# A change to a kernel

A Trainium2 kernel in Tile for eight cores. Each change is traced through the code before it is run; then its result is given, and at the end why.

## The inputs

From the reference program:

~~~python
D_MODEL = 1024
BATCH = 1
SEQ = 256
DEPTH = 2
N_MIXERS = 4
D_FF = 2816
BLOCK = 128
LN_EPS = 1e-5
RMS_EPS = 1e-6
NEG = -1e30
SWA_HEADS = 16
SWA_KV_HEADS = 4
SWA_HEAD_DIM = 64
SWA_WINDOW = 128
MLA_HEADS = 16
MLA_Q_LORA = 768
MLA_KV_LORA = 256
MLA_NOPE = 64
MLA_ROPE = 32
MLA_V = 64
ROPE_THETA = 10000.0
DSA_HEADS = 16
DSA_KV_HEADS = 4
DSA_HEAD_DIM = 64
IDX_HEADS = 8
IDX_DIM = 64
IDX_TOPK = 256
SB_HEADS = 16
SB_HEAD_DIM = 64
ALPHA = (2.0 * DEPTH) ** 0.25
BETA = (8.0 * DEPTH) ** -0.25
kernel_name = "interleaved_hybrid_swa_mla_dsa_stickbreak_macaron"
_drawn_inputs = setup_float32
def setup_float32(seed: int = 0) -> dict:
    key = jax.random.key(0)
    ks = iter(jax.random.split(key, 32))
    def dense(shape, fan_in, scale=1.0):
        return jax.random.normal(next(ks), shape, jnp.float32) * (scale * fan_in ** -0.5)
    def gain(shape):
        return 1.0 + 0.02 * jax.random.normal(next(ks), shape, jnp.float32)
    nA, nB, nC, nD = (_n_layers_of(m) for m in range(N_MIXERS))
    D = D_MODEL
    a_in = (SWA_HEADS + 2 * SWA_KV_HEADS) * SWA_HEAD_DIM
    b_in = MLA_Q_LORA + MLA_KV_LORA + MLA_ROPE
    c_in = (DSA_HEADS + 2 * DSA_KV_HEADS) * DSA_HEAD_DIM + IDX_HEADS * IDX_DIM + IDX_DIM + IDX_HEADS
    d_in = 3 * SB_HEADS * SB_HEAD_DIM
    return {
        "x": jax.random.normal(next(ks), (BATCH, SEQ, D), jnp.float32),
        "ffn1_w_gu": dense((DEPTH, D, 2 * D_FF), D),
        "ffn1_w_down": dense((DEPTH, D_FF, D), D_FF, BETA),
        "ffn2_w_gu": dense((DEPTH, D, 2 * D_FF), D),
        "ffn2_w_down": dense((DEPTH, D_FF, D), D_FF, BETA),
        "ln_g": gain((DEPTH, 3, D)),
        "ln_b": 0.02 * jax.random.normal(next(ks), (DEPTH, 3, D), jnp.float32),
        "a_w_in": dense((nA, D, a_in), D),
        "a_sinks": jax.random.normal(next(ks), (nA, SWA_HEADS), jnp.float32),
        "a_w_o": dense((nA, SWA_HEADS * SWA_HEAD_DIM, D), SWA_HEADS * SWA_HEAD_DIM, BETA),
        "b_w_in": dense((nB, D, b_in), D),
        "b_q_norm": gain((nB, MLA_Q_LORA)),
        "b_w_uq": dense((nB, MLA_Q_LORA, MLA_HEADS * (MLA_NOPE + MLA_ROPE)), MLA_Q_LORA),
        "b_kv_norm": gain((nB, MLA_KV_LORA)),
        "b_w_ukv": dense((nB, MLA_KV_LORA, MLA_HEADS * (MLA_NOPE + MLA_V)), MLA_KV_LORA),
        "b_w_o": dense((nB, MLA_HEADS * MLA_V, D), MLA_HEADS * MLA_V, BETA),
        "c_w_in": dense((nC, D, c_in), D),
        "c_w_o": dense((nC, DSA_HEADS * DSA_HEAD_DIM, D), DSA_HEADS * DSA_HEAD_DIM, BETA),
        "d_w_in": dense((nD, D, d_in), D),
        "d_w_o": dense((nD, SB_HEADS * SB_HEAD_DIM, D), SB_HEADS * SB_HEAD_DIM, BETA),
    }
def setup_float32(seed=0):
    import zlib
    import numpy as np
    out = dict(_drawn_inputs(seed))
    spreads = {}
    factors = {'a_sinks': 4.178, 'b_q_norm': 8.0, 'b_kv_norm': 8.0}
    for name, (base, spread) in spreads.items():
        noise = np.random.default_rng([zlib.crc32(name.encode()), seed]).standard_normal(out[name].shape)
        drawn = base * np.exp(spread * noise) if base else spread * noise
        out[name] = __import__('jax').numpy.asarray(drawn.astype(out[name].dtype))
    for name, factor in factors.items():
        out[name] = (out[name] * factor).astype(out[name].dtype)
    return out
def setup_inputs():
    return {k: jnp.asarray(v).astype(jnp.bfloat16) for k, v in setup_float32(0).items()}
~~~

## The kernel

This version passes the check below.

~~~python
import numpy as np
import concourse.bass as bass
from concourse import mybir
BF = mybir.dt.bfloat16
F32 = mybir.dt.float32
I32 = mybir.dt.int32
ALU = mybir.AluOpType
ACT = mybir.ActivationFunctionType
CORES = ("core_a", "core_b", "hbm")
ALPHA = (2.0 * 2) ** 0.25
LN_EPS = 1e-5
RMS_EPS = 1e-6
NEG = -1e30
FS = 352
KT = 8
def input_shard_spec():
    return {
        "ffn1_w_down": (None, CORES, None),
        "ffn2_w_down": (None, CORES, None),
        "a_sinks": (None, CORES),
        "a_w_o": (None, CORES, None),
        "b_w_uq": (None, None, CORES),
        "b_w_ukv": (None, None, CORES),
        "b_w_o": (None, CORES, None),
    }
def _tables():
    f = np.float32
    import ml_dtypes
    b16 = ml_dtypes.bfloat16
    slopes = np.array([2.0 ** (-8.0 * (i + 1) / 16) for i in range(16)], f)
    qi = np.arange(128)[:, None]
    kj = np.arange(256)[None, :]
    dist = qi + 128 - kj
    ok = (dist >= 0) & (dist < 128)
    bias = np.where(ok[None], -slopes[:, None, None] * dist[None].astype(f), f(NEG)).astype(f)
    bias = bias.reshape(8, 2, 128, 256).transpose(0, 2, 1, 3).copy()
    causal = np.where(dist >= 0, f(0), f(NEG)).astype(f)
    sel = np.zeros((8, 128, 16), f)
    for r in range(8):
        sel[r, 16 * r + np.arange(16), np.arange(16)] = 1
    mask = np.zeros((128, 2, 16), f)
    for p in range(128):
        mask[p, 0, p % 16] = 0.25
        mask[p, 1, p % 16] = 1.0
    bfc = np.concatenate([np.eye(128, dtype=f), mask.reshape(128, 32), np.zeros((128, 128), f)], 1)
    for i in range(32):
        bfc[i, 160 + 64 + i] = 1
        bfc[i, 160 + 96 + i] = 1
        bfc[32 + i, 160 + 64 + i] = 1
        bfc[32 + i, 160 + 96 + i] = 1
    pos = np.arange(256, dtype=f)
    inv = (10000.0 ** (-np.arange(0, 32, 2, dtype=f) / f(32))).astype(f)
    ang = pos[:, None] * inv[None]
    cos, sin = np.cos(ang).astype(f), np.sin(ang).astype(f)
    sc = f(96.0 ** -0.5)
    cs = np.full((128, 256), sc, f)
    cs[64:80] = cs[80:96] = cos.T * sc
    cs[96:112] = -sin.T * sc
    cs[112:128] = sin.T * sc
    kr = np.zeros((8, 32, 2, 2, 16), f)
    for r in range(8):
        for h in range(2):
            t = 128 * h + 16 * r + np.arange(16)
            kr[r, 0:16, 0, h] = kr[r, 16:32, 0, h] = cos[t].T
            kr[r, 0:16, 1, h] = -sin[t].T
            kr[r, 16:32, 1, h] = sin[t].T
    fc = np.concatenate([cs, causal], 1)
    return dict(bias=bias.reshape(8 * 128, 512), sel=sel.reshape(8 * 128, 16).astype(b16), bfc=bfc.astype(b16),
                fc=fc, kr=kr.reshape(8 * 32, 64))
def kernel(tc, ins, outs):
    nc = tc.nc
    out = outs[0]
    G = [list(range(8))]
    T = {k: nc.inline_tensor(v, name="tab_" + k) for k, v in _tables().items()}
    pid = nc.sync.partition_id()
    from contextlib import ExitStack
    with ExitStack() as es:
        wp = es.enter_context(tc.sbuf_pool(name="wts", bufs=1))
        ex = es.enter_context(tc.sbuf_pool(name="exch", bufs=1))
        wk = es.enter_context(tc.sbuf_pool(name="work", bufs=2))
        ps = es.enter_context(tc.psum_pool(name="ps", bufs=1))
        def pst(shape, tag, bufs, dt=F32):
            return ps.tile(shape, dt, tag=tag, name=tag, bufs=bufs)
        def wt(shape, name, dt=BF):
            return wp.tile(shape, dt, name=name)
        xs = wt([128, 2, 1024], "xs")
        bfc = wt([128, 288], "bfc")
        ident = bfc[:, 0:128]
        mask = [bfc[:, 128:144], bfc[:, 144:160]]
        emap = bfc[0:64, 160:288]
        selt = wt([128, 16], "selt")
        vecs = wt([104, 128], "vecs")
        gu = [wt([128, KT, 2, FS], f"gu{i}") for i in range(4)]
        dn = [wt([128, 3, 1024], f"dn{i}") for i in range(4)]
        aq = wt([128, KT, 128], "aq")
        ak = wt([128, KT, 2, 64], "ak")
        av = wt([128, KT, 64], "av")
        awo = wt([128, 1024], "awo")
        biasA = wt([128, 2, 256], "biasA", F32)
        sinkb = wt([128, 2], "sinkb")
        fc = wt([128, 512], "fc", F32)
        cs, causal = fc[:, 0:256], fc[:, 256:512]
        krt = wt([32, 2, 2, 16], "krt", F32)
        bw = wt([128, KT, 1088], "bw")
        uqs = wt([128, 6, 192], "uqs")
        ukvs = wt([128, 2, 256], "ukvs")
        bwo = wt([128, 1024], "bwo")
        gate = [None]
        def ld(o, i, eng=None):
            d = (eng or nc.sync).dma_start(out=o, in_=i)
            if gate[0] is not None:
                tc.add_manual_dep(d.ins, gate[0].ins.name, mybir.DependencyInfo(mybir.DependencyClass.Sync, mybir.DependencyReason.DATA), reason="paced load")
        def kp(ap):
            return ap.rearrange("(k p) f -> p k f", p=128)
        def gu_piece(i, c, n):
            l, src = i // 2, ins[("ffn1", "ffn2")[i % 2] + "_w_gu"]
            st = KT // n
            for g in range(2):
                ld(gu[i][:, c * st:(c + 1) * st, g, :], kp(src[l, c * st * 128:(c + 1) * st * 128, bass.ds(pid * FS + g * 8 * FS, FS)]))
        def dn_piece(i, m):
            l, src = i // 2, ins[("ffn1", "ffn2")[i % 2] + "_w_down"]
            M = 128 if m < 2 else 96
            ld(dn[i][0:M, m, :], src[l, 128 * m:128 * m + M, :])
        def L(f, *a):
            return lambda: f(*a)
        kvh = nc.sync.snap(pid // 2)
        aw = ins["a_w_in"]
        loads = {
            "aq": lambda: ld(aq[:], kp(aw[0, :, bass.ds(pid * 128, 128)])),
            "ak": lambda: ld(ak[:, :, 0, :], kp(aw[0, :, bass.ds(kvh * 64 + 1024, 64)])),
            "av": lambda: ld(av[:], kp(aw[0, :, bass.ds(kvh * 64 + 1280, 64)])),
            "awo": lambda: ld(awo[:], ins["a_w_o"][0, :, :]),
            "bias": lambda: ld(biasA[:].rearrange("p h k -> p (h k)"), T["bias"][bass.ds(pid * 128, 128), :]),
            "fc": lambda: ld(fc[:], T["fc"][:, :]),
            "krt": lambda: ld(krt[:].rearrange("p a b c -> p (a b c)"), T["kr"][bass.ds(pid * 32, 32), :]),
            "uq": lambda: ld(uqs[:], kp(ins["b_w_uq"][0, :, :])),
            "ukv": lambda: ld(ukvs[:], kp(ins["b_w_ukv"][0, :, :])),
            "bwo": lambda: ld(bwo[:], ins["b_w_o"][0, :, :]),
        }
        for k in range(KT):
            loads[f"bw{k}"] = L(lambda k: ld(bw[:, k, 0:1056], ins["b_w_in"][0, 128 * k:128 * k + 128, :]), k)
        for i in range(4):
            for c in range(4):
                loads[f"gu{i}.{c}"] = L(gu_piece, i, c, 4)
            for m in range(3):
                loads[f"dn{i}.{m}"] = L(dn_piece, i, m)
        rx2 = [[ex.tile([128, 1024], BF, name=f"rx{s}_{h}") for h in range(2)] for s in range(2)]
        rx = [rx2[s % 2] for s in range(6)]
        agA = [[ex.tile([128, 8, 8, 16], BF, name=f"ag{s}_{h}") for h in range(2)] for s in range(2)]
        agM = [ex.tile([128, 8, 11, 16], BF, name=f"agm_{h}") for h in range(2)]
        ag = [agA[0], agA[1], agA[0], agM, agA[1]]
        fin = [ex.tile([128, 1024], BF, name=f"fin{h}") for h in range(2)]
        pay = []
        for h in range(2):
            p = ex.tile([128, 11, 16], BF, name=f"pay{h}")
            nc.gpsimd.memset(p[:], 0.0)
            pay.append(p)
        onesd = wt([128, 128], "onesd")
        nc.gpsimd.memset(onesd[:], 1.0 / 1024)
        warm = wt([128, 512], "warm")
        nc.vector.memset(warm[:], 0.0)
        ones = wt([128, 128], "ones")
        nc.gpsimd.memset(ones[:], 1.0)
        alphaI = wt([128, 128], "alphaI", F32)
        alltiles = [t[:] for row in [*rx2, *agA, agM, fin] for t in row]
        cc = es.enter_context(tc.collective(replica_groups=G, shared_outs=alltiles, sems=24))
        sem_i = [0]
        def send(dst, src, **pat):
            s = cc.sems[sem_i[0]]
            sem_i[0] += 1
            inc = cc.remote_dma_broadcast_einops(dst[:], src[:], remote_sem=s, **pat)
            cc.wait_inc(s, inc, acquire=[dst[:]])
        for h in range(2):
            ld(xs[:, h, :], ins["x"][0, 128 * h:128 * h + 128, :])
        ld(bfc[:], T["bfc"][:, :], nc.scalar)
        gu_piece(0, 0, 4)
        ld(selt[:], T["sel"][bass.ds(pid * 128, 128), :])
        for c in range(1, 4):
            gu_piece(0, c, 4)
        for m in range(3):
            dn_piece(0, m)
        vT = wt([128, 104], "vT", F32)
        nsink = wt([128, 2], "nsink", F32)
        uq = wt([128, 6, 2, 128], "uq")
        uqv = uqs[:].rearrange("p k (h f) -> p k h f", h=2)
        wkn = wt([128, 2, 2, 128], "wkn")
        ukv4 = ukvs[:].rearrange("p k (h f) -> p k h f", h=2)
        def load_vecs():
            for k, lo, n in (("ln_g", 0, 48), ("ln_b", 48, 48), ("b_q_norm", 96, 6), ("b_kv_norm", 102, 2)):
                v = ins[k][:, :, :] if n == 48 else ins[k][:, :]
                ld(vecs[lo:lo + n, :], v.flatten().rearrange("(a p) -> a p", p=128))
            ld(sinkb[:], ins["a_sinks"][0:1, :].broadcast_to([128, 2]))
        def prep_vecs():
            vps = pst([128, 104], "g", 4, BF)
            nc.tensor.transpose(vps[:], vecs[:], ident[0:104, 0:104])
            nc.scalar.copy(vT[:], vps[:])
            nc.gpsimd.tensor_scalar(nsink[:], sinkb[:], -1.0, None, ALU.mult)
        def prep_swa():
            nc.gpsimd.tensor_copy(ak[:, :, 1, :], ak[:, :, 0, :])
        def prep_mla():
            nc.gpsimd.memset(wkn[:], 0.0)
            nc.gpsimd.tensor_copy(bw[:, :, 1056:1072], bw[:, :, 1040:1056])
            nc.gpsimd.tensor_copy(bw[:, :, 1072:1088], bw[:, :, 1024:1040])
            nc.gpsimd.tensor_copy(wkn[:, :, :, 0:64], ukv4[:, :, :, 0:64])
            nc.gpsimd.tensor_copy(uq[:, :, :, 96:112], uqv[:, :, :, 80:96])
            nc.gpsimd.tensor_copy(uq[:, :, :, 112:128], uqv[:, :, :, 64:80])
            nc.gpsimd.tensor_copy(uq[:, :, :, 0:96], uqv)
        res = [None, None]
        xT = [wt([128, KT, 128], f"xT{h}") for h in range(2)]
        def prologue(h):
            tp = [pst([128, 4, 128], "d", 2, BF) for _ in range(2)]
            for k in range(KT):
                nc.tensor.transpose(tp[k // 4][:, k % 4, :], xs[:, h, 128 * k:128 * k + 128], ident)
            nc.vector.tensor_copy(xT[h][:, 0:4, :], tp[0][:])
            nc.scalar.copy(xT[h][:, 4:8, :], tp[1][:])
        def own_residual(h):
            rp = pst([128, KT, 16], "y", 2)
            for k in range(KT):
                nc.tensor.matmul(rp[:, k, :], lhsT=xs[:, h, 128 * k:128 * k + 128], rhs=selt[:], start=True, stop=True)
            r = wk.tile([128, KT, 16], F32, name=f"res{h}")
            nc.scalar.copy(r[:], rp[:])
            res[h] = r
        first = [None]
        def mm(*a, **k):
            i = nc.tensor.matmul(*a, **k)
            if first[0] is None:
                first[0] = i
            return i
        def partial_out(s, h, pd):
            sb = wk.tile([128, 1024], BF, name=f"part{h}", bufs=1)
            nc.vector.tensor_copy(sb[:, 0:512], pd[0][:])
            nc.scalar.copy(sb[:, 512:1024], pd[1][:])
            residual(h)
            send(rx[s][h], sb, rearrange="R (S a) f -> S (R a) f")
        MS = [128, 128, 96]
        def act_gate(g, m):
            M = MS[m]
            th = wk.tile([128, 128], F32, name="th", bufs=3)
            nc.scalar.activation(th[0:M, :], g, ACT.Tanh, scale=0.5)
            w = wk.tile([128, 128], F32, name="w", bufs=3)
            nc.vector.scalar_tensor_tensor(w[0:M, :], th[0:M, :], 1.0, g, ALU.add, ALU.mult)
            return w
        def act_up(w, u, m):
            ht = wk.tile([128, 128], BF, name="ht", bufs=6)
            nc.vector.tensor_tensor(ht[0:MS[m], :], w[0:MS[m], :], u, ALU.mult)
            return ht
        def ffn(i, s, h, x, k_outer=False):
            hts = []
            def wgu(k, e, m):
                return gu[i][:, k, e, 128 * m:128 * m + MS[m]]
            if k_outer:
                gs = [pst([128, 2, 128], "g", 4) for _ in range(3)]
                for k in range(KT):
                    for m in range(3):
                        for e in range(2):
                            mm(gs[m][0:MS[m], e, :], lhsT=wgu(k, e, m), rhs=x(k), start=(k == 0 and e == 0), stop=(k == KT - 1 and e == 1))
                for m in range(3):
                    w = act_gate(gs[m][0:MS[m], 0, :], m)
                    hts.append(act_up(w, gs[m][0:MS[m], 1, :], m))
                yield
            else:
                for m in range(3):
                    g, u = [pst([128, 128], "g", 4) for _ in range(2)]
                    for k in range(KT):
                        mm(g[0:MS[m], :], lhsT=wgu(k, 0, m), rhs=x(k), start=(k == 0), stop=(k == KT - 1))
                    w = act_gate(g[0:MS[m], :], m)
                    for k in range(KT):
                        mm(u[0:MS[m], :], lhsT=wgu(k, 1, m), rhs=x(k), start=(k == 0), stop=(k == KT - 1))
                    hts.append(act_up(w, u[0:MS[m], :], m))
                    yield
            pd = [pst([128, 512], "d", 2) for _ in range(2)]
            for ms in ((0, 1), (2,)):
                for n in range(2):
                    for m in ms:
                        mm(pd[n][:], lhsT=hts[m][0:MS[m], :], rhs=dn[i][0:MS[m], m, 512 * n:512 * n + 512], start=(m == 0), stop=(m == 2))
            partial_out(s, h, pd)
            yield
        def rsqrt(v, n, between=()):
            between = list(between)
            def t(tag):
                return wk.tile([128, n], F32, name=f"{tag}{n}", bufs=4)
            y, a, b, d, r = [t("nr_" + c) for c in "yabdr"]
            nc.vector.tensor_scalar(y[:].bitcast(I32), v[:].bitcast(I32), -0.5, 1596981248.0, ALU.mult, ALU.add)
            if between:
                between.pop(0)()
            nc.vector.scalar_tensor_tensor(a[:], y[:], 0.668156087398529, y[:], ALU.mult, ALU.mult)
            if between:
                between.pop(0)()
            nc.vector.tensor_tensor(b[:], a[:], v[:], ALU.mult)
            nc.vector.scalar_tensor_tensor(d[:], b[:], -2.078683976856639, b[:], ALU.add, ALU.mult)
            nc.vector.scalar_tensor_tensor(r[:], d[:], 1.9424988349539405, y[:], ALU.add, ALU.mult)
            return r
        ypt = [None, None]
        def residual(h):
            ypt[h] = pst([128, 10, 16], "y", 2)[:]
            mm(ypt[h][:, 0:KT, :].rearrange("p k a -> p (k a)"), lhsT=alphaI[:], rhs=res[h][:].rearrange("p k a -> p (k a)"), start=True, stop=False, skip_group_check=True)
        def reduce_partials(s, h, mk):
            yp = ypt[h]
            for k in range(KT):
                mm(yp[:, k, :], lhsT=rx[s][h][:, 128 * k:128 * k + 128], rhs=mk, start=False, stop=(k == KT - 1), skip_group_check=True)
            yy = wk.tile([128, KT, 2, 16], BF, name="yy")
            nc.vector.tensor_copy(yy[:, :, 0, :], yp[:, 0:KT, :])
            nc.scalar.activation(yy[:, :, 1, :], yp[:, 0:KT, :], ACT.Square)
            return yp, yy
        def normalize(h, yp, yy, li):
            st = yp[:, KT:KT + 2, :]
            for k in range(KT):
                mm(st, lhsT=onesd[:], rhs=yy[:, k, :, :], start=(k == 0), stop=(k == KT - 1))
            msq = wk.tile([128, 16], F32, name="msq")
            nc.scalar.activation(msq[:], st[:, 0, :], ACT.Square)
            mu = wk.tile([128, 1, 16], F32, name="mu")
            nc.scalar.copy(mu[:, 0, :], st[:, 0, :])
            v = wk.tile([128, 16], F32, name="v")
            nc.vector.scalar_tensor_tensor(v[:], st[:, 1, :], LN_EPS, msq[:], ALU.add, ALU.subtract)
            cen = wk.tile([128, KT, 16], F32, name="cen")
            cg = wk.tile([128, KT, 16], F32, name="cg")
            gv = vT[:, 8 * li:8 * li + 8].unsqueeze(2).broadcast_to([128, KT, 16])
            bv = vT[:, 48 + 8 * li:56 + 8 * li].unsqueeze(2).broadcast_to([128, KT, 16])
            rstd = rsqrt(v, 16, (lambda: nc.vector.tensor_tensor(cen[:], yp[:, 0:KT, :], mu[:].broadcast_to([128, KT, 16]), ALU.subtract),
                                 lambda: nc.vector.tensor_tensor(cg[:], cen[:], gv, ALU.mult)))
            xn = wk.tile([128, KT, 16], F32, name="xn")
            nc.vector.tensor_tensor(xn[:], cg[:], rstd[:].unsqueeze(1).broadcast_to([128, KT, 16]), ALU.mult)
            return xn, bv
        def norm_send(s, h, mk, li):
            yp, yy = reduce_partials(s, h, mk)
            yield
            xn, bv = normalize(h, yp, yy, li)
            xb = wk.tile([128, KT, 16], BF, name="xb")
            nc.vector.tensor_tensor(xb[:], xn[:], bv, ALU.add)
            send(ag[s][h], xb, repeat="R p k a -> S p R k a")
            r = wk.tile([128, KT, 16], F32, name=f"res{h}")
            nc.gpsimd.tensor_tensor(r[:], xn[:], bv, ALU.add)
            res[h] = r
            yield
        def norm_mla(s, h, mk, li):
            yp, yy = reduce_partials(s, h, mk)
            yield
            xn, bv = normalize(h, yp, yy, li)
            r = wk.tile([128, KT, 16], F32, name=f"res{h}")
            nc.vector.tensor_tensor(r[:], xn[:], bv, ALU.add)
            res[h] = r
            xo = wk.tile([128, KT, 2, 16], BF, name="xo")
            nc.vector.tensor_copy(xo[:, :, 0, :], r[:])
            nc.vector.tensor_tensor(xo[:, :, 1, :], r[:], xo[:, :, 0, :], ALU.subtract)
            yield
            cp = pst([128, 10, 2, 16], "g", 4)
            for t in range(10):
                c0, M = (128 * t, 128) if t < 8 else (1024 + 32 * (t - 8), 32)
                for k in range(KT):
                    mm(cp[0:M, t], lhsT=bw[:, k, c0:c0 + M], rhs=xo[:, k], start=(k == 0), stop=(k == KT - 1))
            cl = wk.tile([128, 10, 16], F32, name="cl")
            nc.scalar.copy(cl[:, 0:8], cp[:, 0:8, 1, :])
            nc.scalar.copy(cl[0:32, 8:10], cp[0:32, 8:10, 1, :])
            c = wk.tile([128, 10, 16], F32, name="c")
            nc.vector.tensor_tensor(c[:, 0:8], cl[:, 0:8], cp[:, 0:8, 0, :], ALU.add)
            sq = wk.tile([128, KT, 16], BF, name="sq")
            nc.vector.tensor_tensor(sq[:], c[:, 0:8], c[:, 0:8], ALU.mult)
            cgm = wk.tile([128, KT, 16], F32, name="cgm")
            nc.gpsimd.tensor_tensor(cgm[:], c[:, 0:8], vT[:, 96:104].unsqueeze(2).broadcast_to([128, KT, 16]), ALU.mult)
            nc.vector.tensor_tensor(c[0:32, 8:10], cl[0:32, 8:10], cp[0:32, 8:10, 0, :], ALU.add)
            yield
            sp = pst([128, 2, 16], "g", 4)
            for t in range(6):
                mm(sp[:, 0, :], lhsT=ones[:], rhs=sq[:, t, :], start=(t == 0), stop=(t == 5))
            for t in range(6, 8):
                mm(sp[:, 1, :], lhsT=ones[:], rhs=sq[:, t, :], start=(t == 6), stop=(t == 7))
            hr = wk.tile([128, 32], F32, name="hr")
            nc.vector.tensor_scalar(hr[:, 0:16], sp[:, 0, :], 1.0 / 768, RMS_EPS, ALU.mult, ALU.add)
            nc.vector.tensor_scalar(hr[:, 16:32], sp[:, 1, :], 1.0 / 256, RMS_EPS, ALU.mult, ALU.add)
            kr = wk.tile([32, 3, 16], F32, name="kr")
            nc.gpsimd.tensor_tensor(kr[:, 0:2], c[0:32, 8:10], krt[:, :, h, :], ALU.mult)
            nc.gpsimd.tensor_tensor(kr[:, 2], kr[:, 0], kr[:, 1], ALU.add)
            nc.gpsimd.tensor_copy(pay[h][0:32, 10, :], kr[:, 2])
            klo = wk.tile([32, 16], F32, name="klo")
            nc.gpsimd.tensor_tensor(klo[:], kr[:, 2], pay[h][0:32, 10, :], ALU.subtract)
            nc.gpsimd.tensor_copy(pay[h][32:64, 10, :], klo[:])
            rr = rsqrt(hr, 32)
            ckf = wk.tile([128, 2, 16], F32, name="ckf")
            nc.vector.tensor_tensor(ckf[:], cgm[:, 6:8], rr[:, 16:32].unsqueeze(1).broadcast_to([128, 2, 16]), ALU.mult)
            nc.scalar.copy(pay[h][:, 6:8], ckf[:])
            nc.vector.tensor_tensor(pay[h][:, 0:6], cgm[:, 0:6], rr[:, 0:16].unsqueeze(1).broadcast_to([128, 6, 16]), ALU.mult)
            nc.vector.tensor_tensor(pay[h][:, 8:10], ckf[:], pay[h][:, 6:8], ALU.subtract)
            send(ag[s][h], pay[h], repeat="R p k a -> S p R k a")
            yield
        def softmax_pv(h, S, bias, init, V, wo, s, sink):
            nk = h + 1
            P = wk.tile([128, 2, 256], BF, name="P")
            for hd in range(2):
                sb = wk.tile([128, 256], F32, name="sb", bufs=4)
                nm = wk.tile([128, 1], F32, name="nm", bufs=4)
                nc.vector.tensor_tensor_reduce(sb[:, 0:128 * nk], S[hd][:, 0:128 * nk], bias(hd), -1.0, init(hd), ALU.add, ALU.min, nm[:])
                sm = wk.tile([128, 1], F32, name="sm", bufs=4)
                pu = wk.tile([128, 256], BF, name="pu", bufs=4)
                nc.scalar.activation(pu[:, 0:128 * nk], sb[:, 0:128 * nk], ACT.Exp, bias=nm[:], scale=-1.0, accum_out=sm[:])
                if sink:
                    se = wk.tile([128, 1], F32, name="se", bufs=4)
                    nc.scalar.activation(se[:], nsink[:, hd:hd + 1], ACT.Exp, bias=nm[:], scale=-1.0)
                    nc.vector.tensor_tensor(sm[:], sm[:], se[:], ALU.add)
                rc = wk.tile([128, 1], F32, name="rc", bufs=4)
                nc.vector.reciprocal(rc[:], sm[:])
                nc.vector.tensor_scalar(P[:, hd, 0:128 * nk], pu[:, 0:128 * nk], rc[:], None, ALU.mult)
            yield
            pt = [pst([128, nk, 128], "g", 4, BF) for _ in range(2)]
            pts = wk.tile([128, 2, 2, 128], BF, name="pts")
            for hd in range(2):
                for kb in range(nk):
                    nc.tensor.transpose(pt[hd][:, kb, :], P[:, hd, 128 * kb:128 * kb + 128], ident)
            nc.vector.tensor_copy(pts[:, 0, 0:nk, :], pt[0][:])
            nc.scalar.copy(pts[:, 1, 0:nk, :], pt[1][:])
            yield
            op = pst([128, 128], "g", 4)
            for hd in range(2):
                for kb in range(nk):
                    mm(op[64 * hd:64 * hd + 64, :], lhsT=V(kb, hd), rhs=pts[:, hd, kb, :], start=(kb == 0), stop=(kb == nk - 1))
            oT = wk.tile([128, 128], BF, name="oT")
            nc.scalar.copy(oT[:], op[:])
            yield
            pd = [pst([128, 512], "d", 2) for _ in range(2)]
            for n in range(2):
                mm(pd[n][:], lhsT=oT[:], rhs=wo[:, 512 * n:512 * n + 512], start=True, stop=True)
            partial_out(s, h, pd)
            yield
        kTa = wt([128, 256], "kTa")
        Va = wt([128, 2, 64], "Va")
        def swa(s, h, x):
            qk = pst([128, 2, 128], "g", 4)
            for e, w in ((0, aq), (1, ak)):
                for k in range(KT):
                    lw = w[:, k, :] if e == 0 else w[:, k, :, :].rearrange("p d f -> p (d f)")
                    mm(qk[:, e, :], lhsT=lw, rhs=x(k), start=(k == 0), stop=(k == KT - 1))
            qT = wk.tile([128, 128], BF, name="qT")
            nc.scalar.mul(qT[:], qk[:, 0, :], 0.125)
            nc.vector.tensor_copy(kTa[:, 128 * h:128 * h + 128], qk[:, 1, :])
            vtp = pst([64, 128], "g", 4)
            for k in range(KT):
                mm(vtp[:], lhsT=av[:, k, :], rhs=x(k), start=(k == 0), stop=(k == KT - 1))
            vts = wk.tile([64, 128], BF, name="vts")
            nc.scalar.copy(vts[:], vtp[:])
            yield
            nk = h + 1
            S = []
            for hd in range(2):
                sp = pst([128, 256], "g", 4)
                mm(sp[:, 0:128 * nk], lhsT=qT[64 * hd:64 * hd + 64, :], rhs=kTa[64 * hd:64 * hd + 64, 0:128 * nk], start=True, stop=True)
                S.append(sp)
            vp = pst([128, 64], "g", 4, BF)
            nc.tensor.transpose(vp[:], vts[:], ident[0:64, 0:64])
            nc.scalar.copy(Va[:, h, :], vp[:])
            off = 128 * (1 - h)
            yield from softmax_pv(h, S, lambda hd: biasA[:, hd, off:256], lambda hd: nsink[:, hd:hd + 1], lambda kb, hd: Va[:, kb, :], awo, s, True)
        kTb = wt([128, 2, 256], "kTb", F32)
        Vb = wt([128, 2, 128], "Vb")
        def mla(s, h):
            e = ag[s - 1][h]
            kp_ = pst([128, 2, 128], "g", 4)
            for hd in range(2):
                for t in range(4):
                    mm(kp_[:, hd, :], lhsT=wkn[:, t % 2, hd, :], rhs=e[:, :, 6 + t, :], start=(t == 0), stop=False)
                mm(kp_[:, hd, :], lhsT=emap, rhs=e[0:64, :, 10, :], start=False, stop=True)
            nc.scalar.copy(kTb[:, :, 128 * h:128 * h + 128], kp_[:])
            ckv = wk.tile([128, 2, 8, 16], BF, name="ckv")
            for t in range(2):
                nc.vector.tensor_copy(ckv[:, t], e[:, :, 6 + t, :])
            qp = pst([128, 2, 128], "g", 4)
            for hd in range(2):
                for t in range(6):
                    mm(qp[:, hd, :], lhsT=uq[:, t, hd, :], rhs=e[:, :, t, :], start=(t == 0), stop=(t == 5))
            qT = wk.tile([128, 2, 128], F32, name="qTb")
            nc.vector.tensor_tensor(qT[:], qp[:], cs[:, 128 * h:128 * h + 128].unsqueeze(1).broadcast_to([128, 2, 128]), ALU.mult)
            vp = pst([128, 128], "g", 4)
            for t in range(2):
                mm(vp[:], lhsT=ckv[:, t].rearrange("p r a -> p (r a)"), rhs=ukv4[:, t, :, 64:128], start=(t == 0), stop=(t == 1))
            nc.scalar.copy(Vb[:, h, :], vp[:])
            yield
            nk = h + 1
            S = []
            for hd in range(2):
                sp = pst([128, 256], "g", 4)
                mm(sp[:, 0:128 * nk], lhsT=qT[:, hd, :], rhs=kTb[:, hd, 0:128 * nk], start=True, stop=True)
                S.append(sp)
            off = 128 * (1 - h)
            yield from softmax_pv(h, S, lambda hd: causal[:, off:256], lambda hd: 3.0e38, lambda kb, hd: Vb[:, kb, 64 * hd:64 * hd + 64], bwo, s, False)
        def norm_out(s, h, mk, li):
            yp, yy = reduce_partials(s, h, mk)
            yield
            xn, bv = normalize(h, yp, yy, li)
            xb = wk.tile([128, KT, 16], BF, name="xb")
            nc.vector.tensor_tensor(xb[:], xn[:], bv, ALU.add)
            yield
            fp = pst([16, 1024], "g", 4, BF)
            for k in range(KT):
                nc.tensor.transpose(fp[:, 128 * k:128 * k + 128], xb[:, k, :], ident)
            fo = wk.tile([16, 1024], BF, name="fo")
            nc.vector.tensor_copy(fo[:, 0:512], fp[:, 0:512])
            nc.scalar.copy(fo[:, 512:1024], fp[:, 512:1024])
            send(fin[h], fo, repeat="R a f -> S (R a) f")
            nc.sync.dma_start(out=out[0, 128 * h:128 * h + 128, :], in_=fin[h][:])
            yield
        def program(h):
            x = [lambda k: xT[h][:, k, :]] + [(lambda k, s=s: ag[s][h][:, :, k, :]) for s in range(5)]
            yield from ffn(0, 0, h, x[0], k_outer=(h == 0))
            yield from norm_send(0, h, mask[0], 0)
            yield from swa(1, h, x[1])
            yield from norm_send(1, h, mask[1], 1)
            yield from ffn(1, 2, h, x[2])
            yield from norm_send(2, h, mask[0], 2)
            yield from ffn(2, 3, h, x[3])
            yield from norm_mla(3, h, mask[0], 3)
            yield from mla(4, h)
            yield from norm_send(4, h, mask[1], 4)
            yield from ffn(3, 5, h, x[5])
            yield from norm_out(5, h, mask[0], 5)
        plan = """
        A:GU0 prep_vecs B:F0 A:D
        B:F1 B:F2 A:R aq ak av prep_swa A:S
        B:D awo bias
        A:Q gu1.0 gu1.1
        B:R gu1.2 gu1.3
        A:SC B:S dn1.0
        A:PT A:PV A:WO
        B:Q dn1.1 dn1.2 gu2.0
        A:R gu2.1 gu2.2
        B:SC A:S gu2.3
        B:PT B:PV B:WO
        A:F0 B:R dn2.0 dn2.1 dn2.2
        A:F1 B:S A:F2 A:D
        B:F0 A:R bw0 bw1 bw2 bw3
        B:F1 A:S B:F2 B:D
        A:F0 B:R bw4 bw5 bw6 bw7
        A:F1 B:S A:F2 A:D
        B:F0 A:R uq ukv fc krt prep_mla
        B:F1 A:S B:F2 A:C B:D A:C2 bwo
        A:KQ gu3.0 gu3.1
        B:R A:SC B:S A:PT A:PV A:WO B:C gu3.2 gu3.3
        B:C2 A:R dn3.0 dn3.1 dn3.2
        A:S B:KQ B:SC A:F0 B:PT B:PV B:WO A:F1 A:F2
        B:R A:D B:S
        B:F0 A:R B:F1 A:S B:F2 A:O B:D B:R B:S B:O
        """
        progs = {"A": program(0), "B": program(1)}
        preps = {"prep_vecs": prep_vecs, "prep_swa": prep_swa, "prep_mla": prep_mla}
        ET = mybir.EngineType
        with tc.manual_schedule(engines={ET.PE, ET.SP}):
            wu = pst([128, 512], "g", 4)
            for _ in range(14):
                nc.tensor.matmul(wu[:], lhsT=onesd[:], rhs=warm[:], start=True, stop=True)
            prologue(0)
            prologue(1)
            own_residual(0)
            own_residual(1)
            load_vecs()
            nc.vector.tensor_scalar(alphaI[:], ident, ALPHA, None, ALU.mult)
            for w in plan.split():
                if ":" in w:
                    first[0] = None
                    next(progs[w[0]])
                    if first[0] is not None:
                        gate[0] = first[0]
                elif w in preps:
                    preps[w]()
                else:
                    loads[w]()
            for p in progs.values():
                assert next(p, "end") == "end"
~~~

## The check

Each version is built for the chip and then run in the instruction-level simulator with its race detector on. The run must end, and the outputs must be finite and agree with the reference within bounds. A version can fail by a data race, a semaphore race, a deadlock, NaN or inf, wrong values, a read of memory that it has not written, or a refusal by the build. The simulator fills memory that was never written with NaN and refuses most reads of bytes that still belong to an earlier tile. Tile gives a tile its slot at its first write; tiles of one tag take their slots in the order in which the code first writes them, while other ready work may be reordered; a deadlock over slots is found when the kernel is built.

## Change 1, to the kernel above

~~~diff
--- before.py
+++ after.py
@@ -161,7 +161,7 @@
         nc.vector.memset(warm[:], 0.0)
         ones = wt([128, 128], "ones")
         nc.gpsimd.memset(ones[:], 1.0)
-        alphaI = wt([128, 128], "alphaI", F32)
+        bva = wt([128, 48], "bva", F32)
         alltiles = [t[:] for row in [*rx2, *agA, agM, fin] for t in row]
         cc = es.enter_context(tc.collective(replica_groups=G, shared_outs=alltiles, sems=24))
         sem_i = [0]
@@ -194,6 +194,7 @@
             vps = pst([128, 104], "g", 4, BF)
             nc.tensor.transpose(vps[:], vecs[:], ident[0:104, 0:104])
             nc.scalar.copy(vT[:], vps[:])
+            nc.gpsimd.tensor_scalar(bva[:], vT[:, 48:96], ALPHA, None, ALU.mult)
             nc.gpsimd.tensor_scalar(nsink[:], sinkb[:], -1.0, None, ALU.mult)
         def prep_swa():
             nc.gpsimd.tensor_copy(ak[:, :, 1, :], ak[:, :, 0, :])
@@ -217,8 +218,9 @@
             rp = pst([128, KT, 16], "y", 2)
             for k in range(KT):
                 nc.tensor.matmul(rp[:, k, :], lhsT=xs[:, h, 128 * k:128 * k + 128], rhs=selt[:], start=True, stop=True)
-            r = wk.tile([128, KT, 16], F32, name=f"res{h}")
-            nc.scalar.copy(r[:], rp[:])
+            r = wk.tile([128, 2, KT, 16], BF, name=f"res{h}")
+            nc.scalar.mul(r[:, 0], rp[:], ALPHA)
+            nc.vector.scalar_tensor_tensor(r[:, 1], rp[:], ALPHA, r[:, 0], ALU.mult, ALU.subtract)
             res[h] = r
         first = [None]
         def mm(*a, **k):
@@ -230,7 +232,6 @@
             sb = wk.tile([128, 1024], BF, name=f"part{h}", bufs=1)
             nc.vector.tensor_copy(sb[:, 0:512], pd[0][:])
             nc.scalar.copy(sb[:, 512:1024], pd[1][:])
-            residual(h)
             send(rx[s][h], sb, rearrange="R (S a) f -> S (R a) f")
         MS = [128, 128, 96]
         def act_gate(g, m):
@@ -254,18 +255,22 @@
                     for m in range(3):
                         for e in range(2):
                             mm(gs[m][0:MS[m], e, :], lhsT=wgu(k, e, m), rhs=x(k), start=(k == 0 and e == 0), stop=(k == KT - 1 and e == 1))
+                yield
+                ws = [act_gate(gs[m][0:MS[m], 0, :], m) for m in range(3)]
                 for m in range(3):
-                    w = act_gate(gs[m][0:MS[m], 0, :], m)
-                    hts.append(act_up(w, gs[m][0:MS[m], 1, :], m))
+                    hts.append(act_up(ws[m], gs[m][0:MS[m], 1, :], m))
                 yield
             else:
                 for m in range(3):
                     g, u = [pst([128, 128], "g", 4) for _ in range(2)]
                     for k in range(KT):
                         mm(g[0:MS[m], :], lhsT=wgu(k, 0, m), rhs=x(k), start=(k == 0), stop=(k == KT - 1))
-                    w = act_gate(g[0:MS[m], :], m)
                     for k in range(KT):
                         mm(u[0:MS[m], :], lhsT=wgu(k, 1, m), rhs=x(k), start=(k == 0), stop=(k == KT - 1))
+                    yield
+                    w = act_gate(g[0:MS[m], :], m)
+                    if m == 2:
+                        yield
                     hts.append(act_up(w, u[0:MS[m], :], m))
                     yield
             pd = [pst([128, 512], "d", 2) for _ in range(2)]
@@ -273,39 +278,37 @@
                 for n in range(2):
                     for m in ms:
                         mm(pd[n][:], lhsT=hts[m][0:MS[m], :], rhs=dn[i][0:MS[m], m, 512 * n:512 * n + 512], start=(m == 0), stop=(m == 2))
+            yield
             partial_out(s, h, pd)
             yield
-        def rsqrt(v, n, between=()):
-            between = list(between)
-            def t(tag):
-                return wk.tile([128, n], F32, name=f"{tag}{n}", bufs=4)
-            y, a, b, d, r = [t("nr_" + c) for c in "yabdr"]
+        def rsqrt_tiles(n):
+            return [wk.tile([128, n], F32, name=f"nr_{c}{n}", bufs=4) for c in "yabdr"]
+        def rsqrt_head(v, y, a):
             nc.vector.tensor_scalar(y[:].bitcast(I32), v[:].bitcast(I32), -0.5, 1596981248.0, ALU.mult, ALU.add)
-            if between:
-                between.pop(0)()
             nc.vector.scalar_tensor_tensor(a[:], y[:], 0.668156087398529, y[:], ALU.mult, ALU.mult)
-            if between:
-                between.pop(0)()
-            nc.vector.tensor_tensor(b[:], a[:], v[:], ALU.mult)
+        def rsqrt_tail(y, b, d, r):
             nc.vector.scalar_tensor_tensor(d[:], b[:], -2.078683976856639, b[:], ALU.add, ALU.mult)
             nc.vector.scalar_tensor_tensor(r[:], d[:], 1.9424988349539405, y[:], ALU.add, ALU.mult)
-            return r
         ypt = [None, None]
         def residual(h):
             ypt[h] = pst([128, 10, 16], "y", 2)[:]
-            mm(ypt[h][:, 0:KT, :].rearrange("p k a -> p (k a)"), lhsT=alphaI[:], rhs=res[h][:].rearrange("p k a -> p (k a)"), start=True, stop=False, skip_group_check=True)
+            for e in range(2):
+                mm(ypt[h][:, 0:KT, :].rearrange("p k a -> p (k a)"), lhsT=ident, rhs=res[h][:, e].rearrange("p k a -> p (k a)"), start=(e == 0), stop=False, skip_group_check=True)
         def reduce_partials(s, h, mk):
+            residual(h)
             yp = ypt[h]
             for k in range(KT):
                 mm(yp[:, k, :], lhsT=rx[s][h][:, 128 * k:128 * k + 128], rhs=mk, start=False, stop=(k == KT - 1), skip_group_check=True)
+            return yp
+        def normalize(yp, li):
             yy = wk.tile([128, KT, 2, 16], BF, name="yy")
             nc.vector.tensor_copy(yy[:, :, 0, :], yp[:, 0:KT, :])
             nc.scalar.activation(yy[:, :, 1, :], yp[:, 0:KT, :], ACT.Square)
-            return yp, yy
-        def normalize(h, yp, yy, li):
+            yield
             st = yp[:, KT:KT + 2, :]
             for k in range(KT):
                 mm(st, lhsT=onesd[:], rhs=yy[:, k, :, :], start=(k == 0), stop=(k == KT - 1))
+            yield
             msq = wk.tile([128, 16], F32, name="msq")
             nc.scalar.activation(msq[:], st[:, 0, :], ACT.Square)
             mu = wk.tile([128, 1, 16], F32, name="mu")
@@ -316,29 +319,44 @@
             cg = wk.tile([128, KT, 16], F32, name="cg")
             gv = vT[:, 8 * li:8 * li + 8].unsqueeze(2).broadcast_to([128, KT, 16])
             bv = vT[:, 48 + 8 * li:56 + 8 * li].unsqueeze(2).broadcast_to([128, KT, 16])
-            rstd = rsqrt(v, 16, (lambda: nc.vector.tensor_tensor(cen[:], yp[:, 0:KT, :], mu[:].broadcast_to([128, KT, 16]), ALU.subtract),
-                                 lambda: nc.vector.tensor_tensor(cg[:], cen[:], gv, ALU.mult)))
+            y, a, b, d, r = rsqrt_tiles(16)
+            rsqrt_head(v, y, a)
+            nc.vector.tensor_tensor(cen[:], yp[:, 0:KT, :], mu[:].broadcast_to([128, KT, 16]), ALU.subtract)
+            nc.vector.tensor_tensor(b[:], a[:], v[:], ALU.mult)
+            nc.vector.tensor_tensor(cg[:], cen[:], gv, ALU.mult)
+            yield
+            rsqrt_tail(y, b, d, r)
+            yield
             xn = wk.tile([128, KT, 16], F32, name="xn")
-            nc.vector.tensor_tensor(xn[:], cg[:], rstd[:].unsqueeze(1).broadcast_to([128, KT, 16]), ALU.mult)
+            nc.vector.tensor_tensor(xn[:], cg[:], r[:].unsqueeze(1).broadcast_to([128, KT, 16]), ALU.mult)
             return xn, bv
+        def split_res(h, ra):
+            r = wk.tile([128, 2, KT, 16], BF, name=f"res{h}")
+            nc.gpsimd.tensor_copy(r[:, 0], ra[:])
+            nc.gpsimd.tensor_tensor(r[:, 1], ra[:], r[:, 0], ALU.subtract)
+            res[h] = r
         def norm_send(s, h, mk, li):
-            yp, yy = reduce_partials(s, h, mk)
-            yield
-            xn, bv = normalize(h, yp, yy, li)
+            yp = reduce_partials(s, h, mk)
+            yield
+            xn, bv = yield from normalize(yp, li)
             xb = wk.tile([128, KT, 16], BF, name="xb")
             nc.vector.tensor_tensor(xb[:], xn[:], bv, ALU.add)
             send(ag[s][h], xb, repeat="R p k a -> S p R k a")
-            r = wk.tile([128, KT, 16], F32, name=f"res{h}")
-            nc.gpsimd.tensor_tensor(r[:], xn[:], bv, ALU.add)
-            res[h] = r
+            xa = wk.tile([128, KT, 16], F32, name="xa")
+            nc.gpsimd.tensor_scalar(xa[:], xn[:], ALPHA, None, ALU.mult)
+            ra = wk.tile([128, KT, 16], F32, name="ra")
+            nc.gpsimd.tensor_tensor(ra[:], xa[:], bva[:, 8 * li:8 * li + 8].unsqueeze(2).broadcast_to([128, KT, 16]), ALU.add)
+            split_res(h, ra)
             yield
         def norm_mla(s, h, mk, li):
-            yp, yy = reduce_partials(s, h, mk)
-            yield
-            xn, bv = normalize(h, yp, yy, li)
-            r = wk.tile([128, KT, 16], F32, name=f"res{h}")
+            yp = reduce_partials(s, h, mk)
+            yield
+            xn, bv = yield from normalize(yp, li)
+            r = wk.tile([128, KT, 16], F32, name="rf")
             nc.vector.tensor_tensor(r[:], xn[:], bv, ALU.add)
-            res[h] = r
+            ra = wk.tile([128, KT, 16], F32, name="ra")
+            nc.gpsimd.tensor_scalar(ra[:], r[:], ALPHA, None, ALU.mult)
+            split_res(h, ra)
             xo = wk.tile([128, KT, 2, 16], BF, name="xo")
             nc.vector.tensor_copy(xo[:, :, 0, :], r[:])
             nc.vector.tensor_tensor(xo[:, :, 1, :], r[:], xo[:, :, 0, :], ALU.subtract)
@@ -348,6 +366,7 @@
                 c0, M = (128 * t, 128) if t < 8 else (1024 + 32 * (t - 8), 32)
                 for k in range(KT):
                     mm(cp[0:M, t], lhsT=bw[:, k, c0:c0 + M], rhs=xo[:, k], start=(k == 0), stop=(k == KT - 1))
+            yield
             cl = wk.tile([128, 10, 16], F32, name="cl")
             nc.scalar.copy(cl[:, 0:8], cp[:, 0:8, 1, :])
             nc.scalar.copy(cl[0:32, 8:10], cp[0:32, 8:10, 1, :])
@@ -364,6 +383,7 @@
                 mm(sp[:, 0, :], lhsT=ones[:], rhs=sq[:, t, :], start=(t == 0), stop=(t == 5))
             for t in range(6, 8):
                 mm(sp[:, 1, :], lhsT=ones[:], rhs=sq[:, t, :], start=(t == 6), stop=(t == 7))
+            yield
             hr = wk.tile([128, 32], F32, name="hr")
             nc.vector.tensor_scalar(hr[:, 0:16], sp[:, 0, :], 1.0 / 768, RMS_EPS, ALU.mult, ALU.add)
             nc.vector.tensor_scalar(hr[:, 16:32], sp[:, 1, :], 1.0 / 256, RMS_EPS, ALU.mult, ALU.add)
@@ -374,7 +394,10 @@
             klo = wk.tile([32, 16], F32, name="klo")
             nc.gpsimd.tensor_tensor(klo[:], kr[:, 2], pay[h][0:32, 10, :], ALU.subtract)
             nc.gpsimd.tensor_copy(pay[h][32:64, 10, :], klo[:])
-            rr = rsqrt(hr, 32)
+            y, a, b, d, rr = rsqrt_tiles(32)
+            rsqrt_head(hr, y, a)
+            nc.vector.tensor_tensor(b[:], a[:], hr[:], ALU.mult)
+            rsqrt_tail(y, b, d, rr)
             ckf = wk.tile([128, 2, 16], F32, name="ckf")
             nc.vector.tensor_tensor(ckf[:], cgm[:, 6:8], rr[:, 16:32].unsqueeze(1).broadcast_to([128, 2, 16]), ALU.mult)
             nc.scalar.copy(pay[h][:, 6:8], ckf[:])
@@ -405,6 +428,7 @@
             for hd in range(2):
                 for kb in range(nk):
                     nc.tensor.transpose(pt[hd][:, kb, :], P[:, hd, 128 * kb:128 * kb + 128], ident)
+            yield
             nc.vector.tensor_copy(pts[:, 0, 0:nk, :], pt[0][:])
             nc.scalar.copy(pts[:, 1, 0:nk, :], pt[1][:])
             yield
@@ -412,12 +436,14 @@
             for hd in range(2):
                 for kb in range(nk):
                     mm(op[64 * hd:64 * hd + 64, :], lhsT=V(kb, hd), rhs=pts[:, hd, kb, :], start=(kb == 0), stop=(kb == nk - 1))
+            yield
             oT = wk.tile([128, 128], BF, name="oT")
             nc.scalar.copy(oT[:], op[:])
             yield
             pd = [pst([128, 512], "d", 2) for _ in range(2)]
             for n in range(2):
                 mm(pd[n][:], lhsT=oT[:], rhs=wo[:, 512 * n:512 * n + 512], start=True, stop=True)
+            yield
             partial_out(s, h, pd)
             yield
         kTa = wt([128, 256], "kTa")
@@ -428,12 +454,13 @@
                 for k in range(KT):
                     lw = w[:, k, :] if e == 0 else w[:, k, :, :].rearrange("p d f -> p (d f)")
                     mm(qk[:, e, :], lhsT=lw, rhs=x(k), start=(k == 0), stop=(k == KT - 1))
+            vtp = pst([64, 128], "g", 4)
+            for k in range(KT):
+                mm(vtp[:], lhsT=av[:, k, :], rhs=x(k), start=(k == 0), stop=(k == KT - 1))
+            yield
             qT = wk.tile([128, 128], BF, name="qT")
             nc.scalar.mul(qT[:], qk[:, 0, :], 0.125)
             nc.vector.tensor_copy(kTa[:, 128 * h:128 * h + 128], qk[:, 1, :])
-            vtp = pst([64, 128], "g", 4)
-            for k in range(KT):
-                mm(vtp[:], lhsT=av[:, k, :], rhs=x(k), start=(k == 0), stop=(k == KT - 1))
             vts = wk.tile([64, 128], BF, name="vts")
             nc.scalar.copy(vts[:], vtp[:])
             yield
@@ -445,6 +472,7 @@
                 S.append(sp)
             vp = pst([128, 64], "g", 4, BF)
             nc.tensor.transpose(vp[:], vts[:], ident[0:64, 0:64])
+            yield
             nc.scalar.copy(Va[:, h, :], vp[:])
             off = 128 * (1 - h)
             yield from softmax_pv(h, S, lambda hd: biasA[:, hd, off:256], lambda hd: nsink[:, hd:hd + 1], lambda kb, hd: Va[:, kb, :], awo, s, True)
@@ -460,7 +488,7 @@
             nc.scalar.copy(kTb[:, :, 128 * h:128 * h + 128], kp_[:])
             ckv = wk.tile([128, 2, 8, 16], BF, name="ckv")
             for t in range(2):
-                nc.vector.tensor_copy(ckv[:, t], e[:, :, 6 + t, :])
+                nc.gpsimd.tensor_copy(ckv[:, t], e[:, :, 6 + t, :])
             qp = pst([128, 2, 128], "g", 4)
             for hd in range(2):
                 for t in range(6):
@@ -478,18 +506,20 @@
                 sp = pst([128, 256], "g", 4)
                 mm(sp[:, 0:128 * nk], lhsT=qT[:, hd, :], rhs=kTb[:, hd, 0:128 * nk], start=True, stop=True)
                 S.append(sp)
+            yield
             off = 128 * (1 - h)
             yield from softmax_pv(h, S, lambda hd: causal[:, off:256], lambda hd: 3.0e38, lambda kb, hd: Vb[:, kb, 64 * hd:64 * hd + 64], bwo, s, False)
         def norm_out(s, h, mk, li):
-            yp, yy = reduce_partials(s, h, mk)
-            yield
-            xn, bv = normalize(h, yp, yy, li)
+            yp = reduce_partials(s, h, mk)
+            yield
+            xn, bv = yield from normalize(yp, li)
             xb = wk.tile([128, KT, 16], BF, name="xb")
             nc.vector.tensor_tensor(xb[:], xn[:], bv, ALU.add)
             yield
             fp = pst([16, 1024], "g", 4, BF)
             for k in range(KT):
                 nc.tensor.transpose(fp[:, 128 * k:128 * k + 128], xb[:, k, :], ident)
+            yield
             fo = wk.tile([16, 1024], BF, name="fo")
             nc.vector.tensor_copy(fo[:, 0:512], fp[:, 0:512])
             nc.scalar.copy(fo[:, 512:1024], fp[:, 512:1024])
@@ -511,36 +541,34 @@
             yield from ffn(3, 5, h, x[5])
             yield from norm_out(5, h, mask[0], 5)
         plan = """
-        A:GU0 prep_vecs B:F0 A:D
-        B:F1 B:F2 A:R aq ak av prep_swa A:S
-        B:D awo bias
-        A:Q gu1.0 gu1.1
-        B:R gu1.2 gu1.3
-        A:SC B:S dn1.0
-        A:PT A:PV A:WO
-        B:Q dn1.1 dn1.2 gu2.0
-        A:R gu2.1 gu2.2
-        B:SC A:S gu2.3
-        B:PT B:PV B:WO
-        A:F0 B:R dn2.0 dn2.1 dn2.2
-        A:F1 B:S A:F2 A:D
-        B:F0 A:R bw0 bw1 bw2 bw3
-        B:F1 A:S B:F2 B:D
-        A:F0 B:R bw4 bw5 bw6 bw7
-        A:F1 B:S A:F2 A:D
-        B:F0 A:R uq ukv fc krt prep_mla
-        B:F1 A:S B:F2 A:C B:D A:C2 bwo
+        A:GU prep_vecs A:a B:F0 B:a0 A:D B:F1 B:a1 A:P B:F2 B:w2 B:h2
+        A:R A:y aq ak av prep_swa B:D A:S A:L1 A:L2 A:L3 awo bias B:P
+        A:Q gu1.0 gu1.1 A:q
+        B:R B:y gu1.2 gu1.3
+        A:SC B:S B:L1 A:SM B:L2 B:L3 dn1.0
+        A:PT A:pc A:PV A:oc A:WO A:P
+        B:Q B:q dn1.1 dn1.2 gu2.0
+        A:R A:y gu2.1 gu2.2
+        B:SC A:S A:L1 B:SM A:L2 A:L3 gu2.3
+        B:PT B:pc B:PV B:oc B:WO B:P
+        A:F0 A:a0 B:R B:y A:F1 dn2.0 B:S A:a1 B:L1 A:F2 A:w2 B:L2 A:h2 B:L3 A:D A:P
+        dn2.1 dn2.2
+        B:F0 B:a0 A:R A:y B:F1 bw0 bw1 A:S B:a1 A:L1 B:F2 B:w2 A:L2 B:h2 A:L3 B:D B:P
+        bw2 bw3
+        A:F0 A:a0 B:R B:y A:F1 bw4 bw5 B:S A:a1 B:L1 A:F2 A:w2 B:L2 A:h2 B:L3 A:D A:P
+        bw6 bw7
+        B:F0 B:a0 A:R A:y B:F1 uq ukv A:S B:a1 A:L1 B:F2 B:w2 A:L2 B:h2 A:L3 prep_mla B:D A:C A:c B:P A:C2 A:c2 fc krt bwo
         A:KQ gu3.0 gu3.1
-        B:R A:SC B:S A:PT A:PV A:WO B:C gu3.2 gu3.3
-        B:C2 A:R dn3.0 dn3.1 dn3.2
-        A:S B:KQ B:SC A:F0 B:PT B:PV B:WO A:F1 A:F2
-        B:R A:D B:S
-        B:F0 A:R B:F1 A:S B:F2 A:O B:D B:R B:S B:O
+        B:R B:y A:SC B:S A:SM B:L1 B:L2 B:L3 A:PT A:pc A:PV A:oc A:WO A:P B:C B:c gu3.2 gu3.3
+        B:C2 B:c2 A:R A:y dn3.0 dn3.1 dn3.2
+        A:S A:L1 A:L2 A:L3 B:KQ B:SC B:SM A:F0 A:a0 B:PT B:pc B:PV B:oc B:WO B:P A:F1 A:a1 A:F2 A:w2 A:h2
+        A:D B:R B:y A:P B:S B:L1 B:L2 B:L3
+        B:F0 B:a0 A:R A:y B:F1 A:S B:a1 A:L1 B:F2 B:w2 A:L2 B:h2 A:L3 B:D B:P A:O A:o B:R B:y B:S B:L1 B:L2 B:L3 B:O B:o
         """
         progs = {"A": program(0), "B": program(1)}
         preps = {"prep_vecs": prep_vecs, "prep_swa": prep_swa, "prep_mla": prep_mla}
         ET = mybir.EngineType
-        with tc.manual_schedule(engines={ET.PE, ET.SP}):
+        with tc.manual_schedule(engines={ET.PE, ET.SP, ET.DVE, ET.Activation, ET.Pool}):
             wu = pst([128, 512], "g", 4)
             for _ in range(14):
                 nc.tensor.matmul(wu[:], lhsT=onesd[:], rhs=warm[:], start=True, stop=True)
@@ -549,7 +577,6 @@
             own_residual(0)
             own_residual(1)
             load_vecs()
-            nc.vector.tensor_scalar(alphaI[:], ident, ALPHA, None, ALU.mult)
             for w in plan.split():
                 if ":" in w:
                     first[0] = None
~~~

### Trace

1. The diff in order.
- `alphaI` (512 B, F32) goes; `bva` `[128,48]` F32 comes, written by Pool in `prep_vecs`.
- `own_residual`: `res{h}` becomes `[128,2,KT,16]` BF, a high and a low half, already times ALPHA; ACT and DVE read `rp` (tag "y").
- `partial_out` loses `residual(h)`; it moves into `reduce_partials`.
- `ffn`: new yields between matmuls, gate, up and output.
- `rsqrt` splits into tiles, head and tail; `normalize` becomes a generator; `split_res` and the tiles `xa`, `ra`, `rf` are new.
- `norm_mla`, `softmax_pv`, `swa`, `mla`, `norm_out`: more yields; the `vtp` matmuls move up; the `ckv` copies move to Pool.
- The plan is rewritten, moving the loads `fc krt` among others.
- `manual_schedule` now also holds DVE, Activation and Pool.

2. `alphaI` and `bva`. Is any use of `alphaI` left? The write before the plan is deleted, and `residual` now takes `lhsT=ident`. `bva` is written from `vT[:, 48:96]` right after `nc.scalar.copy(vT[:], vps[:])`, in `prep_vecs`, the second word of the plan. Its first read is in A:L3 of the second line. Both operands lie in SBUF, so Pool may touch them. Closed.

3. `res` split. Size is 2·8·16·2 = 512 B, the same as 8·16·4. `scalar_tensor_tensor(r[:, 1], rp[:], ALPHA, r[:, 0], ...)` has one PSUM tensor and one SBUF tensor, which the Trainium skill's PSUM page allows on VectorE. `r[:, 0]` is written by ACT first. In `residual`, e=0 has `start=True`, and e=1 and the eight mask matmuls have `start=False`, so they add onto bits set over all 128 columns. High plus low in bf16 keeps about 16 bits. Does the `st` group in the same bank destroy the sum? Its `start=(k == 0)` clears bits, not data, and comes after all adds to `yp`. Closed.

4. Do the yields match the plan? `ffn` with `k_outer`: GU a D P. Otherwise: F0 a0 F1 a1 F2 w2 h2 D P, since m=2 yields three times. `norm_send`: R, then y, S, L1, L2 inside `normalize`, then L3. `swa`: Q q SC, then SM PT pc PV oc WO P. `norm_mla`: R y S L1 L2 L3 C c C2 c2. `mla`: KQ SC, then SM PT pc PV oc WO P. `norm_out`: R y S L1 L2 L3 O o. Walking A through the plan meets these names in this order: GU a D P, R y S L1 L2 L3, Q q SC SM PT pc PV oc WO P, and so on to O o. B does too, with F0 a0 F1 a1 F2 w2 h2 D P in place of GU a D P. Each label therefore runs the segment that its name says.

5. Tag "y", 2 slots. First writes after `own_residual` alternate A, B, A, B. The last reader of a tile is `cen` in L1. A's next R always follows A's L1, for instance A:L1 on line 2 and the next A:R eight lines later in the plan. The same holds for B. Closed.

6. Tag "d", 2 slots, taken in pairs. Every D or WO must follow the previous P: A:D..A:P, B:D..B:P, A:WO A:P, B:WO B:P, then A:D A:P, B:D B:P. On the late line `B:D A:C A:c B:P`, C uses tag "g". `A:D B:R B:y A:P` then has B:D only a line later. Closed.

7. Tag "g", 4 slots. `wu` plus three `gs` makes 4; `vps` is the fifth and takes the slot of `wu`, which has no reader left after its 14 matmuls. B:F0 needs two slots after A:a. A:Q takes `qk` and `vtp`, freed by A:q; A:SC takes two `sp` and `vp`, freed in A:SM before A:PT takes two. A:KQ takes three whose readers are in the same segment, so A:SC can take two more. B:KQ, B:SC, B:SM, then A:F0 goes the same way. No first write waits on a reader that comes later in the code. With five engines held to code order, dependences that all point backwards cannot form a cycle. Closed for slots.

8. Work tags. `w` and `th` have 3 buffers and A:a makes three of each, read at once afterwards. `ht` has 6; A's three are read at A:D, while B has only a0 before that. `res{h}` is written in L3 and read in the next R. `xa`, `ra` and `rf` add 3 KiB in all; the growth is small.

9. The moved loads. Each load word must precede the first segment that reads its tile.
- `aq ak av prep_swa` precede A:Q. `awo bias` precede A:Q too, and the readers are in SM and WO.
- `gu1`, `dn1`, `gu2`, `dn2`, `gu3`, `dn3` precede the F and D that use them: `dn2.1 dn2.2`, for instance, come right after the first ffn(1) of A, whose weights are `gu1` and `dn1`; `dn2` is read only in ffn(2).
- `bw0` to `bw7`, `uq` and `ukv` precede `prep_mla`.
- `fc` precedes A:KQ, where `cs` is read first. `bwo` precedes A:WO.
- `krt` is left: which segment reads it?

10. In `norm_mla`, after `mm(sp[:, 1, :], ...)` the diff puts a `yield` (end of C2). The next segment, c2, opens with `hr` and holds `nc.gpsimd.tensor_tensor(kr[:, 0:2], c[0:32, 8:10], krt[:, :, h, :], ALU.mult)`. The plan line ends `A:C A:c B:P A:C2 A:c2 fc krt bwo`. So A:c2 issues the read of `krt` before `loads["krt"]` issues its only write, `ld(krt[:]..., T["kr"][...])`. Before the change the line had `uq ukv fc krt prep_mla` ahead of A:C and A:C2.

11. Could something else fill `krt` or save the order? `krt = wt([32, 2, 2, 16], "krt", F32)` has no memset and no other write, and the name appears elsewhere only in this read. Tile tracks the DMA as a write after that read, so the DMA must wait for the multiply rather than feed it. Pool is now held to code order, and no schedule can reverse a dependence derived from code order. The multiply for h=0 therefore reads 32 partitions × 64 B (the h=0 halves of a 128 B row pair) that nobody has written. For h=1, B:c2 comes later and is covered.

12. What the read would carry on: `kr[:, 2]` goes into `pay[0][0:32, 10, :]`, then by the broadcast into every core's `agM`, and through `emap` into `kTb`. NaN would follow there, but the unwritten read comes earlier.

13. The remaining places. The `ckv` copies on Pool read `e` in SBUF, legal, after the same acquire. The `vtp` matmuls moved above the `qT` copies use their own bank. `norm_out` still reads `fin[h]` after its send. Nothing there fails.

14. Weighing. Slots, yields and the accumulate bits hold. The read of `krt` in A:c2 before its load is certain on every schedule and on all eight cores, and stands ahead of any NaN in an output. The forecast is a failure by a read of memory that was never written, met at the read itself or when Tile finds no write to give the tile its slot.

Verdict before the run: it reads memory that it has not written, or goes out of bounds (chance of passing: 3 in 100).

### Result

The version read memory that it had not written, or went out of bounds.

~~~text
concourse.bass_interp.WorkerFailure: Worker process crashed during simulation: 1 (exit code 1), 2 (exit code 1), 3 (exit code 1), 4 (exit code 1), 5 (exit code 1), 6 (exit code 1), 7 (exit code 1), 8 (exit code 1)
Worker 1 raised RuntimeError: Attempt to read data for sbuf tensor krt_127 (id: 25) accessed memory that's uninitialized
(The other workers' errors are in this exception's `raised`, and on stderr.)
~~~

## Trying a fix

Steps 10 and 11 found it: `krt_127` in the message is the tile `krt`, and "uninitialized" is its read in A:c2 ahead of the load word `krt`. All eight workers crashed, but only worker 1's error is printed. The repair must issue the load earlier; `fc` and `bwo` still precede their readers.

~~~diff
--- before.py
+++ after.py
@@ -558,5 +558,5 @@
         A:F0 A:a0 B:R B:y A:F1 bw4 bw5 B:S A:a1 B:L1 A:F2 A:w2 B:L2 A:h2 B:L3 A:D A:P
         bw6 bw7
-        B:F0 B:a0 A:R A:y B:F1 uq ukv A:S B:a1 A:L1 B:F2 B:w2 A:L2 B:h2 A:L3 prep_mla B:D A:C A:c B:P A:C2 A:c2 fc krt bwo
+        B:F0 B:a0 A:R A:y B:F1 uq ukv krt A:S B:a1 A:L1 B:F2 B:w2 A:L2 B:h2 A:L3 prep_mla B:D A:C A:c B:P A:C2 A:c2 fc bwo
         A:KQ gu3.0 gu3.1
         B:R B:y A:SC B:S A:SM B:L1 B:L2 B:L3 A:PT A:pc A:PV A:oc A:WO A:P B:C B:c gu3.2 gu3.3
~~~

The load of `krt` is now traced before A:c2 and B:c2, so both multiplies depend on it. Its gate is the first matmul of B:F1, already issued, and `krt` has its own slot, so neither a cycle nor more space arises. Every other load word still precedes its first reader. The build already passed its slot search. What is left is a fault after the old crash, such as a race or wrong values from the new residual halves; none shows in the code. Chance of passing: 91 in 100.

The patched version passed the check.

The run confirms that `krt` was the only fault the check could find: with its load after `uq ukv`, A:c2 reads written bytes (the patched version was not run on a chip). That cures the fault. The multiply waits for the DMA, a dependence the data needs. Of the change, only the late place of `krt` in the plan is given up. No other load word needs moving.

## Why change 1 failed

Tile takes the order of a read and a write of one tile from the order in which the code issues them, here the words of `plan` and the yields that cut the segments. A load issued after its reader becomes a write that waits for the read. The passing kernel had `krt` ahead of `prep_mla`, and so ahead of both A:C and A:C2, whatever those segments held.

A chip would be harmed too (not run): it would multiply by leftover SBUF bytes, and `pay[0]` would broadcast the result into every core's MLA keys.

The trace in hindsight. Step 10 decided it by setting `A:c2` against the later word `krt`, and step 11 excluded any other writer.

Step 5 is false in "the next A:R eight lines later in the plan": `A:L1` stands on the plan's second line and the next `A:R` on its eighth, six lines later. The order it needed still holds.

Step 11 is false in "32 partitions × 64 B (the h=0 halves of a 128 B row pair)": `krt` is `[32, 2, 2, 16]` F32, 256 B per partition, and `krt[:, :, 0, :]` covers 2·16·4 = 128 B of it, in two runs of 64 B.

The first result settles the doubt left in step 14: the build went through, and the failure came at the read in simulation. The patched version passed, which agrees with what the trace closed on slots, yields and accumulate bits.

To carry over. When a schedule written as a word list is rewritten and segments are split by new yields, find for each load word the first segment or prep word that reads its tile, and check that the load word stands before it.
